# A change to a kernel

A Trainium2 kernel in raw Bass. Each change is traced through the code before it is run; then its result is given, and at the end why.

## The inputs

From the reference program:

~~~python
D_MODEL = 1024
BATCH = 1
SEQ = 256
DEPTH = 4
DEC_BATCH = 8
DEC_SEQ = 1
PAST_LEN = 1024
PAGE_SIZE = 128
N_MIXERS = 3
N_LAYERS_NSA = (DEPTH + 2) // 3
N_LAYERS_HGRN = (DEPTH + 1) // 3
N_LAYERS_SSD = DEPTH // 3
ADA_CHUNKS = 6
NORM_EPS = 1e-6
D_FF = 4 * D_MODEL
NSA_HEADS = 16
NSA_HEAD_DIM = D_MODEL // NSA_HEADS
NSA_KV_HEADS = 4
NSA_GROUP = NSA_HEADS // NSA_KV_HEADS
CMP_STRIDE = 16
CMP_LEN = 2 * CMP_STRIDE
CMP_HIDDEN = 2 * NSA_HEAD_DIM
SEL_BLOCK = 64
SEL_TOP_N = 16
WINDOW = 512
WIN_Q_BLOCK = 128
SEL_Q_BLOCK = 16
NSA_Q_W = NSA_HEADS * NSA_HEAD_DIM
NSA_KV_W = NSA_KV_HEADS * NSA_HEAD_DIM
NSA_IN_W = NSA_Q_W + 6 * NSA_KV_W + 3 * NSA_HEADS
REL_BUCKETS = 32
REL_MAX_DIST = 128
HG_EXPAND = 128
HG_HEADS = D_MODEL // HG_EXPAND
HG_DK = HG_EXPAND
HG_DV = D_MODEL // HG_HEADS
HG_CHUNK = 64
HG_IN_W = 2 * HG_HEADS * HG_DK + 2 * HG_HEADS * HG_DV
SSD_D_INNER = 2 * D_MODEL
SSD_HEAD_DIM = 64
SSD_HEADS = SSD_D_INNER // SSD_HEAD_DIM
SSD_GROUPS = 8
~~~

The reference program's inputs, by name, type and shape:

~~~text
x_prompt: float32 [1, 256, 1024]
x_sample: float32 [8, 1, 1024]
cache_nsa_kv: float32 [2, 80, 128, 4, 4, 64]
cache_nsa_win: float32 [2, 8, 512, 2, 4, 64]
state_hgrn: float32 [1, 8, 8, 128, 128]
state_ssd: float32 [1, 8, 32, 64, 128]
state_ssd_conv: float32 [1, 8, 3, 4096]
page_table: int32 [8, 8]
c_prompt: float32 [1, 1024]
c_sample: float32 [8, 1024]
rel_bias: float32 [32, 16]
hgrn_lower_bounds: float32 [4, 1024]
w_ada: float32 [4, 1024, 6144]
b_ada: float32 [4, 6144]
norm_gains: float32 [4, 4, 1024]
w_mlp_in: float32 [4, 1024, 4096]
w_mlp_out: float32 [4, 4096, 1024]
nsa_w_in: float32 [2, 1024, 2608]
nsa_cmp_pos: float32 [2, 2, 32, 64]
nsa_cmp_w1: float32 [2, 2, 2048, 128]
nsa_cmp_w2: float32 [2, 2, 128, 64]
nsa_w_out: float32 [2, 1024, 1024]
hg_w_in: float32 [1, 1024, 4096]
hg_norm: float32 [1, 128]
hg_w_out: float32 [1, 1024, 1024]
ssd_w_in: float32 [1, 1024, 6176]
ssd_conv_w: float32 [1, 4, 4096]
ssd_conv_b: float32 [1, 4096]
ssd_dt_bias: float32 [1, 32]
ssd_a_log: float32 [1, 32]
ssd_d: float32 [1, 32]
ssd_norm: float32 [1, 2048]
ssd_w_out: float32 [1, 2048, 1024]
~~~

## The kernel

This version passes the check below. Parts that the changes do not touch are left out, as marked.

~~~python
import math
from contextlib import ExitStack
import numpy as np
import concourse.bass as bass
from concourse import mybir
F32 = mybir.dt.float32
I32 = mybir.dt.int32
ALU = mybir.AluOpType
ACT = mybir.ActivationFunctionType
AX = mybir.AxisListType
D = 1024
DT = D // 128
SEQ = 256
NB = 8
# ... lines 15 to 21 left out
PAST = 1024
PAGE = 128
PAGES = PAST // PAGE
N_PHYS = NB * PAGES * 5 // 4
HEADS = 16
KV = 4
HD = 64
GRP = HEADS // KV
CMP = 16
N_CMP_P = SEQ // CMP - 1
N_CMP_S = PAST // CMP - 1
SEL = 64
WIN = 512
BUCKETS = 32
HG_H = 8
# ... lines 37 to 43 left out
ZT = SSD_I // 128
# ... lines 45 to 59 left out
    wide, at = [], {}
    def put(name, a):
        a = np.asarray(a, np.float32).reshape(128, -1)
        at[name] = (sum(x.shape[1] for x in wide), a.shape[1])
# ... lines 64 to 109 left out
        self.sem, self.base, self.given = sem, 0, 0
    def at(self, k):
        return self.base + k
    def on(self, instruction, by=1, times=1):
        self.given += by * times
        return instruction.then_inc(self.sem, by)
    def close(self):
        self.base += self.given
        self.given = 0
def stepper(engine, counter):
    def step(instruction):
        counter.on(instruction)
        engine.wait_ge(counter.sem, counter.at(counter.given))
    return step
def bc(ap, axis, n):
    ap = ap.unsqueeze(axis)
    shape = list(ap.shape)
    shape[axis] = n
    return ap.broadcast_to(shape)
def hybrid_trunk(nc, a, outs, consts, stop=None):
    (y_p, y_s, kv_p, kv_s, win_p, win_s, hg_p, hg_s, ssd_p, ssd_s, conv_p, conv_s) = outs
    ctx = ExitStack()
    with ctx:
# ... lines 133 to 140 left out
        hT = sb("hT", [128, DT, T])
# ... lines 142 to 155 left out
        PS = ctx.enter_context(nc.psum_tensor("PS", [128, 8, 512], F32))
# ... lines 157 to 189 left out
        loaded2 = signal("loaded2")
# ... lines 191 to 200 left out
        given = signal("given")
        taken = signal("taken")
        fetched = [signal(f"fetched{i}") for i in range(4)]
# ... lines 204 to 262 left out
        def stage_prepare():
# ... lines 264 to 269 left out
            relb = P(HEADS, rows=32)
# ... lines 271 to 287 left out
            with nc.Block() as block:
                @block.sync
                def _(sp):
# ... lines 291 to 303 left out
                    sp.wait_ge(loaded2.sem, loaded2.at(16))
# ... lines 305 to 313 left out
                def _(v):
# ... lines 315 to 334 left out
                    for n in range(8):
                        v.wait_ge(aux_ready.sem, aux_ready.at(3 + n))
                        src = PS[:, 4 + n % 4, :].rearrange("p (h t) -> p h t", h=4)
                        dst = mats[:, n // 4, 4 * (n % 4):4 * (n % 4) + 4, :]
# ... lines 339 to 343 left out
                        v.sem_inc(aux_taken.sem, 1)
                        aux_taken.given += 1
                    v.sem_inc(given.sem, 1)
# ... lines 347 to 351 left out
                    v.sem_inc(taken.sem, 1)
# ... lines 353 to 372 left out
                def _(pe):
# ... lines 374 to 394 left out
                    for i in range(2):
                        for n in range(N_CMP_P):
                            w = nar[:, o + n * SEQ + i * 128:o + n * SEQ + (i + 1) * 128]
                            ins = nc.tensor.matmul(PS[:, 5, i * 240 + n * HEADS:i * 240 + (n + 1) * HEADS],
                                                   w, relb, start=True, stop=True)
                    aux_ready.on(ins)
                    pe.wait_ge(loaded2.sem, loaded2.at(48))
# ... lines 402 to 417 left out
        def ada_bias(l, bank, i, first, turn):
            dst = mod[:, l % 2, bass.ds(i * turn + first, 4), :]
            bias = par[:, bass.ds(i * turn + (128 + l * 48 + first), 4)]
# ... lines 421 to 446 left out
        def stage_norm(l, which):
# ... lines 448 to 451 left out
            with nc.Block() as block:
                @block.scalar
                def _(act):
# ... lines 455 to 460 left out
                    if not post:
                        for t in range(DT):
                            act.wait_ge(taken.sem, taken.at(t + 1))
                            nc.scalar.activation(hT[:, t, 0:SEQ], hT[:, t, 0:SEQ], ACT.Identity,
                                                 bias=md[:, part * DT + t, 0:1])
# ... lines 466 to 644 left out
        scores_ready = signal("scores_ready")
        scores_taken = signal("scores_taken")
# ... lines 647 to 649 left out
        pt_ready = signal("pt_ready")
        pt_taken = signal("pt_taken")
        pt_taken2 = signal("pt_taken2")
        out_ready = signal("out_ready")
        out_taken = signal("out_taken")
# ... lines 655 to 659 left out
        tok_rows = row_no[:, 128:256].rearrange("p (r b) -> p r b", r=2)
        cache_rows = a["cache_nsa_kv"].rearrange("l g t r k d -> (l g t r) (k d)")
# ... lines 662 to 713 left out
        def stage_nsa_in(l):
            L = l // 3
# ... lines 716 to 722 left out
            with nc.Block() as block:
# ... lines 724 to 791 left out
                def _(v):
# ... lines 793 to 796 left out
                    for par2 in range(2):
                        for at in range(2):
                            for h in range(2):
                                rows = slice(64 * h, 64 * h + 64)
                                dst = p["qpad"][rows, par2::2, at, par2 * 16 + 8 * at + 4 * h:par2 * 16 + 8 * at + 4 * h + 4]
                                src = p["qT"][rows, at, :, SEQ + par2:T:2].rearrange("p g b -> p b g")
                                nc.vector.tensor_copy(dst, src)
                    for j in range(4):
                        v.wait_ge(pt_ready.sem, pt_ready.at(j + 1))
                        dst = (p["kT_sel"], p["kT_win"])[j // 2]
# ... lines 807 to 809 left out
        def stage_nsa_compress(l):
            L = l // 3
# ... lines 812 to 825 left out
            def compressed(act, n):
                r, g = order[n]
                act.wait_ge(out_ready.sem, out_ready.at(n + 1))
# ... lines 829 to 843 left out
            def regroup(i, h, t):
# ... lines 845 to 847 left out
                dst = xt[64 * t:64 * t + 64, j, :].rearrange("p (a k n) -> p a k n", a=2, k=2)[:, :, h]
                return dst[:, :, 0:R], src[:, :, 0:R]
            with nc.Block() as block:
# ... lines 851 to 856 left out
                def _(pool):
                    for n, (r, g) in enumerate(order):
                        if n >= 2:
                            pool.wait_ge(pt_ready.sem, pt_ready.at(8 * (n - 1)))
# ... lines 861 to 869 left out
                def _(pe):
# ... lines 871 to 876 left out
                    def turn(n, j):
                        i = 8 * n + j
                        R = rows(order[n][1])
                        if i >= 2:
                            pe.wait_ge(pt_taken.sem, pt_taken.at(i - 1))
                            pe.wait_ge(pt_taken2.sem, pt_taken2.at(i - 1))
                        for t in range(2):
                            for at in range(2):
                                o = (2 * t + at) * 128
                                ins = nc.tensor.transpose(PS[:, 4 + i % 2, o:o + R],
                                                          G[0:R, n % 2, 2 * j + t, at * 128:(at + 1) * 128],
                                                          ident[0:R, 0:R])
                        pt_ready.on(ins)
                    def out(n):
                        r, g = order[n]
                        pe.wait_ge(given.sem, given.at(n + 1))
                        if n >= 2:
                            pe.wait_ge(out_taken.sem, out_taken.at(n - 1))
# ... lines 895 to 913 left out
                    pe.wait_ge(fetched[0].sem, fetched[0].at(fc[0]))
                    for j in range(8):
                        turn(0, j)
                    for n, (r, g) in enumerate(order):
                        if n + 1 < len(order):
                            pe.wait_ge(fetched[(n + 1) % 2].sem, fetched[(n + 1) % 2].at(fc[n + 1]))
                        for j in range(8):
                            pe.wait_ge(pt_taken.sem, pt_taken.at(8 * n + j + 1))
# ... lines 922 to 939 left out
                def _(v):
                    v.wait_ge(aux_ready.sem, aux_ready.at(1))
                    aux_taken.on(nc.vector.tensor_copy(p["pos"], PS[:, 6, 0:2]))
                    for i in range(8 * len(order)):
                        v.wait_ge(pt_ready.sem, pt_ready.at(i + 1))
                        for t in range(2):
                            dst, src = regroup(i, 0, t)
# ... lines 947 to 949 left out
                def _(act):
                    def regroups(i0, i1):
                        for i in range(i0, min(i1, 8 * len(order))):
                            act.wait_ge(pt_ready.sem, pt_ready.at(i + 1))
                            for t in range(2):
                                dst, src = regroup(i, 1, t)
# ... lines 956 to 959 left out
                    for n, (r, g) in enumerate(order):
# ... lines 961 to 966 left out
                        given.on(nc.scalar.activation(hid[:, 0:m], PS[:, n % 2, 0:m], ACT.Gelu_apprx_tanh,
                                                      bias=p["pos"][:, r:r + 1]))
                    compressed(act, len(order) - 1)
            end_stage()
        def stage_nsa_prompt(l):
# ... lines 972 to 976 left out
            S = P(2, GRP, 2, 256)
            Sc = P(2, GRP, 16)
            small = P(2, 3, GRP * 3)
            PT = P(GRP, 4, 128)
# ... lines 981 to 984 left out
            with nc.Block() as block:
# ... lines 986 to 991 left out
                def _(pe):
                    def scores(n):
                        k, i = groups[n]
                        rows, nk, at = slice(64 * (k % 2), 64 * (k % 2) + 64), 128 * (i + 1), k // 2
                        if n:
                            pe.wait_ge(scores_taken.sem, scores_taken.at(n))
                        for g in range(GRP):
                            q = p["qT"][rows, at, g, i * 128:(i + 1) * 128]
                            nc.tensor.matmul(PS[:, g, 0:nk], q, p["kT_sel"][rows, at, 0:nk], start=True, stop=True)
                            nc.tensor.matmul(PS[:, g, 256:256 + nk], q, p["kT_win"][rows, at, 0:nk],
                                             start=True, stop=True)
                        if n >= 2:
                            pe.wait_ge(pt_taken.sem, pt_taken.at(5 * (n - 1)))
                        for g in range(GRP):
                            ins = nc.tensor.matmul(PS[:, 4, g * 16:g * 16 + N_CMP_P],
                                                   p["qT"][rows, at, g, i * 128:(i + 1) * 128],
                                                   p["kc_p"][rows, at, :], start=True, stop=True)
                        scores_ready.on(ins)
                    scores(0)
                    scores(1)
                    for n, (k, i) in enumerate(groups):
                        pe.wait_ge(probs_ready.sem, probs_ready.at(n + 1))
                        for g in range(GRP):
                            if g >= 2:
                                pe.wait_ge(pt_taken.sem, pt_taken.at(5 * n + g - 1))
                            for r in range(2):
                                for kt in range(i + 1):
                                    ins = nc.tensor.transpose(
                                        PS[:, 5 + g % 2, (2 * r + kt) * 128:(2 * r + kt + 1) * 128],
                                        S[:, n % 2, g, r, kt * 128:(kt + 1) * 128], ident)
                            pt_ready.on(ins)
                        for g in range(GRP):
                            ins = nc.tensor.transpose(PS[0:N_CMP_P, 4, g * 128:(g + 1) * 128],
                                                      Sc[:, n % 2, g, 0:N_CMP_P], ident)
                        pt_ready.on(ins)
                        if n + 2 < len(groups):
                            scores(n + 2)
                        pe.wait_ge(pt_taken.sem, pt_taken.at(5 * n + 5))
                        if n:
                            pe.wait_ge(out_taken.sem, out_taken.at(n))
                        for g in range(GRP):
# ... lines 1033 to 1035 left out
                            for r in range(2):
                                for kt in range(i + 1):
                                    c0 = (768, 1280)[r] + k * HD
                                    ins = nc.tensor.matmul(o, kv[:, kt, c0:c0 + HD], PT[:, g, 2 * r + kt, :],
                                                           start=False, stop=r == 1 and kt == i)
                        out_ready.on(ins)
                @block.vector
                def _(v):
                    step = stepper(v, dve_step)
                    v.wait_ge(loaded.sem, loaded.at(32))
                    def logits(n):
                        k, i = groups[n]
                        b = n % 2
                        v.wait_ge(scores_ready.sem, scores_ready.at(n + 1))
                        if n >= 2:
                            v.wait_ge(pt_ready.sem, pt_ready.at(5 * (n - 1)))
                        for kt in range(i + 1):
                            src = PS[:, 0:4, :].rearrange("p g (r n) -> p g r n", r=2)[:, :, :, kt * 128:(kt + 1) * 128]
                            m = mats[:, i - kt, 4 * k:4 * k + 4, :]
                            nc.vector.tensor_tensor(S[:, b, :, :, kt * 128:(kt + 1) * 128], src, bc(m, 2, 2), ALU.add)
                        src = PS[:, 4, 0:64].rearrange("p (g n) -> p g n", g=GRP)[:, :, 0:N_CMP_P]
                        step(nc.vector.tensor_tensor(Sc[:, b, :, 0:N_CMP_P], src, bcmp[:, i, 4 * k:4 * k + 4, :], ALU.add))
                        v.sem_inc(scores_taken.sem, 1)
                        scores_taken.given += 1
                        nk = 128 * (i + 1)
                        mx = view(n, 0)
                        nc.vector.tensor_reduce(mx[:, :, 1:3], S[:, b, :, :, 0:nk], AX.X, ALU.max)
                        step(nc.vector.tensor_reduce(mx[:, :, 0:1], Sc[:, b, :, 0:N_CMP_P], AX.X, ALU.max))
# ... lines 1064 to 1066 left out
                    for n, (k, i) in enumerate(groups):
# ... lines 1068 to 1070 left out
                        c = Sc[:, b, :, 0:N_CMP_P]
                        step(nc.vector.tensor_tensor(c, c, bc(cmul[:, i], 1, GRP), ALU.mult))
                        step(nc.vector.tensor_reduce(sums[:, :, 0:1], c, AX.X, ALU.add))
# ... lines 1074 to 1077 left out
                        s = S[:, b, :, :, 0:nk]
                        nc.vector.tensor_tensor(s, s, bc(fac[:, :, 1:3], 3, nk), ALU.mult)
                        probs_ready.on(nc.vector.tensor_tensor(c, c, fac[:, :, 0:1].broadcast_to([128, GRP, N_CMP_P]),
                                                               ALU.mult))
                        for g in range(GRP):
                            v.wait_ge(pt_ready.sem, pt_ready.at(5 * n + g + 1))
                            src = PS[:, 5 + g % 2, :].rearrange("p (r n) -> p r n", r=2)[:, :, 0:nk]
                            dst = PT[:, g, :, :].rearrange("p b n -> p (b n)").rearrange("p (r n) -> p r n", r=2)[:, :, 0:nk]
                            pt_taken.on(nc.vector.tensor_copy(dst, src))
                        v.wait_ge(pt_ready.sem, pt_ready.at(5 * n + 5))
                        pt_taken.on(nc.vector.tensor_copy(PTc[0:N_CMP_P].rearrange("p g n -> p (g n)"),
# ... lines 1089 to 1092 left out
                def _(act):
                    step = stepper(act, act_step)
                    def exps(n):
# ... lines 1096 to 1098 left out
                        for g in range(GRP):
                            for r in range(2):
                                s = S[:, b, g, r, 0:nk]
                                nc.scalar.activation(s, s, ACT.Exp, bias=view(n, 0)[:, g, 1 + r:2 + r],
                                                     accum_out=view(n, 1)[:, g, 1 + r:2 + r])
                            c = Sc[:, b, g, 0:N_CMP_P]
                            ins = nc.scalar.activation(c, c, ACT.Exp, bias=view(n, 0)[:, g, 0:1])
# ... lines 1106 to 1108 left out
                    for n, (k, i) in enumerate(groups):
                        act.wait_ge(out_ready.sem, out_ready.at(n + 1))
                        out_taken.on(nc.scalar.activation(
                            hT[:, 2 * k:2 * k + 2, i * 128:(i + 1) * 128],
                            PS[:, 7, 0:256].rearrange("p (t n) -> p t n", t=2), ACT.Copy))
# ... lines 1114 to 1116 left out
        def stage_nsa_sample(l):
            L = l // 3
# ... lines 1119 to 1121 left out
            kw = P(4, KV * HD)
            ktw = P(2, WIN)
            PT = P(13, 32)
            Sc = P(66, rows=32)
            imp = P(64, rows=32)
            misc = P(64, rows=32)
            gr = P(12, rows=32)
            new = P(2, 32, rows=32)
            pn = P(64, rows=NB)
            gtmp = P(12, 16, rows=32)
            relb = P(2 * HEADS, rows=32)
            assert P.at <= p["rest"].at - 6 * KV * HD
            P = Place(p["rest"].at)
            V = P(2, PAGES, KV * HD)
            vw = P(2, 4, KV * HD)
            K = P(2, PAGES, KV * HD)
            S = P(1026, rows=32)
            Sw = P(514, rows=32)
            oh = P(1090, rows=32)
            KT = mT[:, :, :].rearrange("p t n -> p (t n)")[:, 0:2048].rearrange("p (a n) -> p a n", a=2)
            win = a["cache_nsa_win"]
            o0 = NARROW_AT["past"][0]
            with nc.Block() as block:
                @block.sync
                def _(sp):
# ... lines 1147 to 1174 stand in the diff
                    rows = con("sample_rows", NB).rearrange("p (g r) -> p g r", g=4)
                    for g in range(4):
                        ins = nc.tensor.matmul(PS[0:32, 7, g * 48:(g + 1) * 48], rows[:, g, :], gates[0:NB, 2, :],
                                               start=True, stop=True)
                    aux_ready.on(ins)
                    def turn(b, x):
                        i = 6 * b + x
                        if i >= 2:
                            pe.wait_ge(pt_taken.sem, pt_taken.at(i - 1))
                        if x == 0:
                            pe.wait_ge(fetched[b % 2].sem, fetched[b % 2].at(128 * (b // 2 + 1)))
                        if x == 4:
                            pe.wait_ge(loaded2.sem, loaded2.at(16 * (b + 1)))
                        for j in range(4):
                            if x < 4:
                                src = K[:, b % 2, 4 * (x % 2) + j, (x // 2) * 128:(x // 2 + 1) * 128]
                            else:
                                src = kw[:, j, (x - 4) * 128:(x - 3) * 128]
                            ins = nc.tensor.transpose(PS[:, 5 + i % 2, j * 128:(j + 1) * 128], src, ident)
                        pt_ready.on(ins)
                    def score(b, x):
                        i = 6 * b + x
                        pe.wait_ge(pt_taken.sem, pt_taken.at(i + 1))
                        at = x // 2 if x < 4 else x - 4
                        q = p["qpad"][:, b, at, :]
                        last = b % 2 == 1 and at == 1
                        if x < 4:
# ... lines 1202 to 1232 stand in the diff
                        nc.tensor.transpose(PS[0:N_CMP_S, 4, 384:416], Sc[:, 0:N_CMP_S], ident[0:32, 0:32])
# ... lines 1234 to 1246 stand in the diff
                                                 start=True, stop=False)
                                for j in range(PAGES):
                                    nc.tensor.matmul(o, V[:, b2, j, cv], PT[:, j, c], start=False, stop=False)
                                for j in range(4):
                                    nc.tensor.matmul(o, vw[:, b2, j, cv], PT[:, 8 + j, c], start=False, stop=False)
                                nc.tensor.matmul(o, kv[0:NB, 2, 768 + at * 128:896 + at * 128], pn[:, c],
                                                 start=False, stop=False)
                                ins = nc.tensor.matmul(o, kv[0:NB, 2, 1280 + at * 128:1408 + at * 128],
# ... lines 1255 to 1260 stand in the diff
                    v.wait_ge(aux_ready.sem, aux_ready.at(1))
# ... lines 1262 to 1278 stand in the diff
                        step(nc.vector.reciprocal(sm[:, 0:1], sm[:, 0:1]))
                        imp_ready.on(nc.vector.tensor_scalar_mul(Sc[:, 0:N_CMP_S], Sc[:, 0:N_CMP_S], sm[:, 0:1]))
                        v.wait_ge(aux_ready.sem, aux_ready.at(2 + 2 * g))
                        step(nc.vector.tensor_copy(imp[:, 0:N_CMP_S], PS[0:32, 7, 0:N_CMP_S]))
                        step(nc.vector.tensor_tensor(imp[:, 3:59], imp[:, 4:60], imp[:, 3:59], ALU.add))
                        step(nc.vector.tensor_scalar_mul(imp[:, 3:59], imp[:, 3:59], 0.5))
                        step(nc.vector.tensor_reduce(score, imp[:, 3:59].rearrange("p (s i) -> p s i", i=4), AX.X, ALU.add))
                        step(nc.vector.tensor_reduce(low, score, AX.X, ALU.min))
                        step(nc.vector.tensor_scalar(eq, score, low, None, ALU.is_equal))
# ... lines 1288 to 1304 stand in the diff
                        v.wait_ge(exp_ready.sem, exp_ready.at(2 * g + 2))
                        step(nc.vector.reciprocal(sm[:, 1:3], sm[:, 1:3]))
                        gg = gr[:, 3 * g:3 * g + 3]
                        step(nc.vector.tensor_tensor(fc[:, 1:3], sm[:, 1:3], gg[:, 1:3], ALU.mult))
                        step(nc.vector.tensor_scalar_mul(S[:, 0:1025], S[:, 0:1025], fc[:, 1:2]))
                        step(nc.vector.tensor_scalar_mul(Sw[:, 0:513], Sw[:, 0:513], fc[:, 2:3]))
# ... lines 1311 to 1331 stand in the diff
                        exp_ready.on(nc.scalar.activation(c, c, ACT.Exp, bias=nm[:, 0:1], accum_out=sm[:, 0:1]))
                        act.wait_ge(max_ready.sem, max_ready.at(2 * g + 2))
# ... lines 1334 to 1339 stand in the diff
            n0 = st["used"]
            with nc.Block() as block:
                @block.sync
                def _(sp):
                    stream(sp, 2 * depth)
                @block.tensor
                def _(pe):
                    for h in range(2):
                        for d in range(depth):
                            w = unit(pe, n0 + h * depth + d)
                            for m in range(4):
                                for k in range(8):
                                    ins = nc.tensor.matmul(PS[:, 4 * h + m, 0:T], w[:, k, m * 128:(m + 1) * 128],
                                                           src[:, 8 * d + k, :], start=d == 0 and k == 0,
                                                           stop=d == depth - 1 and k == 7)
                            w_used.on(ins)
                @block.scalar
                def _(act):
                    for h in range(2):
                        act.wait_ge(w_used.sem, n0 + (h + 1) * depth)
                        for m in range(4):
                            nc.scalar.activation(mT[:, 4 * h + m, :], PS[:, 4 * h + m, 0:T], ACT.Copy)
            st["used"] += 2 * depth
            end_stage()
        def mixer_nsa(l):
# ... lines 1365 to 1368 left out
            stage_project(hT, 1)
        def stage_in(l, W, plan_units, take, act_extra=None):
# ... lines 1371 to 1373 left out
            with nc.Block() as block:
# ... lines 1375 to 1380 left out
                def _(pe):
                    n = 0
                    for u, kind in enumerate(plan_units):
                        w = unit(pe, n0 + u)
                        for m in range(per[u]):
                            if n >= 4:
                                pe.wait_ge(mm_taken.sem, mm_taken.at(n - 3))
                            for k in range(8):
                                if kind == "fm":
                                    ins = nc.tensor.matmul(PS[:, n % 4, 0:T], w[:, k, m * 128:(m + 1) * 128],
                                                           hT[:, k, :], start=k == 0, stop=k == 7)
                                else:
                                    r = 128 if m < 2 else NB
                                    ins = nc.tensor.matmul(PS[0:r, n % 4, :], hT[:, k, m * 128:m * 128 + r],
# ... lines 1395 to 1413 left out
        def mixer_hgrn(l):
# ... lines 1415 to 1428 left out
            def take(u, m, ps, rows):
                if u < 2:
                    return nc.scalar.activation(q[:, 4 * u + m, :], ps, ACT.Silu)
                if u < 4:
                    return nc.scalar.activation(f[:, 4 * (u - 2) + m, :], ps, ACT.Sigmoid)
                if u < 6:
                    return nc.scalar.activation(v_tok[0:rows, m, (u - 4) * UC:(u - 3) * UC], ps, ACT.Copy)
                return nc.scalar.activation(g[:, 4 * (u - 6) + m, :], ps, ACT.Silu)
# ... lines 1437 to 1441 left out
            with nc.Block() as block:
                @block.vector
                def _(v):
                    step = stepper(v, dve_step)
                    step(nc.vector.tensor_scalar(om, lower[:, :], -1.0, 1.0, ALU.mult, ALU.add))
                    for h in range(HG_H):
                        step(nc.vector.tensor_scalar(f[:, h, :], f[:, h, :], om[:, h:h + 1], lower[:, h:h + 1],
                                                     ALU.mult, ALU.add))
                    given.on(nc.vector.tensor_scalar(k, f, -1.0, 1.0, ALU.mult, ALU.add))
# ... lines 1451 to 1454 left out
                    for h in range(HG_H):
                        ins = nc.vector.tensor_tensor_scan(cum[:, h, :], ones[:, :], E[:, h, :], 0.0, ALU.mult, ALU.add)
# ... lines 1457 to 1464 left out
                    for n, (m, i) in enumerate(levels):
                        v.wait_ge(exp_ready.sem, exp_ready.at(n + 1))
                        if n >= 2:
                            v.wait_ge(scores_ready.sem, scores_ready.at(4 * (n - 1) - 2))
# ... lines 1469 to 1473 left out
                        v.sem_inc(probs_ready.sem, 1)
# ... lines 1475 to 1477 left out
                        for b in range(2 if i is None else 4):
                            w = b if i is None else 4 * n - 2 + b
                            v.wait_ge(scores_ready.sem, scores_ready.at(w + 1))
# ... lines 1481 to 1483 left out
                            else:
                                ins = nc.vector.copy_predicated(
                                    A[:, b // 2, 4 * (b % 2):4 * (b % 2) + 4, :],
                                    bc(masks[:, i, :], 1, 4).bitcast(I32), src.rearrange("p (h n) -> p h n", h=4))
                            scores_taken.on(ins)
                    for b in range(4):
                        w = 4 * len(levels) - 2 + b
                        v.wait_ge(scores_taken.sem, scores_taken.at(w - 3))
                        v.wait_ge(scores_ready.sem, scores_ready.at(w + 1))
                        scores_taken.on(nc.vector.copy_predicated(
                            A[:, b // 2, 4 * (b % 2):4 * (b % 2) + 4, :], bc(masks[:, 7, :], 1, 4).bitcast(I32),
                            PS[:, w % 8, :].rearrange("p (h n) -> p h n", h=4)))
                    last = cum[:, :, SEQ - 1:SEQ].broadcast_to([128, HG_H, SEQ])
                    max_ready.on(nc.vector.tensor_tensor(E, last, cum, ALU.subtract))
                    v.wait_ge(exp_ready.sem, exp_ready.at(len(levels) + 1))
                    v.wait_ge(out_ready.sem, out_ready.at(1))
                    pt_ready.on(nc.vector.tensor_tensor(E, E, k[:, :, 0:SEQ], ALU.mult))
                @block.scalar
                def _(act):
# ... lines 1503 to 1508 left out
                    act.wait_ge(out_ready.sem, out_ready.at(1))
                    out_taken.on(nc.scalar.activation(hT[:, :, 0:SEQ], PS[:, :, 0:SEQ], ACT.Copy))
                @block.tensor
                def _(pe):
                    for n, (m, i) in enumerate(levels + [(0, 7)]):
# ... lines 1514 to 1518 left out
                        for b in range(2 if i is None else 4):
                            w = b if i is None else 4 * n - 2 + b
                            if w >= 8:
                                pe.wait_ge(scores_taken.sem, scores_taken.at(w - 7))
# ... lines 1523 to 1531 left out
                    pe.wait_ge(scores_taken.sem, scores_taken.at(4 * len(levels) + 2))
# ... lines 1533 to 1544 left out
            S = P(4, NB, 128)
            S_at = P.at
            vm = P(NB, 512, rows=NB)
            with nc.Block() as block:
                @block.sync
                def _(sp):
                    src = a["state_hgrn"][0].rearrange("b h k v -> k h b v")
                    for r in range(2):
                        if r:
                            sp.wait_ge(stored2.sem, stored2.at(64))
                            sp.wait_ge(out_ready.sem, out_ready.at(4))
# ... lines 1556 to 1560 left out
                        dst = hg_s[0].rearrange("b h k v -> k h b v")
# ... lines 1562 to 1573 left out
                def _(pe):
# ... lines 1575 to 1592 left out
                    for h in range(HG_H):
# ... lines 1594 to 1596 left out
                        for x in range(2):
                            i = 2 * h + x
                            if i >= 2:
                                pe.wait_ge(pt_taken.sem, pt_taken.at(i - 1))
# ... lines 1601 to 1607 left out
                def _(v):
# ... lines 1609 to 1618 left out
                    for r in range(2):
                        if r:
                            v.wait_ge(pt_ready.sem, pt_ready.at(8))
# ... lines 1622 to 1626 left out
                        for h in range(4):
                            hh = 4 * r + h
                            for x in range(2):
                                i = 2 * hh + x
                                v.wait_ge(pt_ready.sem, pt_ready.at(i + 1))
# ... lines 1632 to 1637 left out
                                v.sem_inc(pt_taken.sem, 1)
                                pt_taken.given += 1
                            v.sem_inc(given.sem, 1)
                            given.given += 1
                    v.wait_ge(out_ready.sem, out_ready.at(HG_H))
# ... lines 1643 to 1673 left out
        def mixer_ssd(l):
# ... lines 1675 to 1740 left out
            with nc.Block() as block:
                @block.scalar
                def _(act):
                    for t in range(CT):
                        given.on(nc.scalar.activation(xb[:, t, 0:SEQ], raw[:, t, 0:SEQ], ACT.Identity,
                                                      bias=conv_b[:, t:t + 1], scale=conv_w[:, 3, t:t + 1]))
# ... lines 1747 to 1757 left out
                def _(v):
# ... lines 1759 to 1773 left out
                    for t in range(CT):
# ... lines 1775 to 1780 left out
                        v.sem_inc(taken.sem, 1)
# ... lines 1782 to 1839 left out
            with nc.Block() as block:
                @block.tensor
                def _(pe):
                    def products(g):
                        b = 4 * (g % 2)
                        if g >= 2:
                            pe.wait_ge(scores_taken.sem, scores_taken.at(g - 1))
# ... lines 1847 to 1855 left out
                    for g in range(SSD_G):
# ... lines 1857 to 1859 left out
                        if g >= 2:
                            pe.wait_ge(out_taken.sem, out_taken.at(g - 1))
# ... lines 1862 to 1869 left out
                def _(v):
                    step = stepper(v, dve_step)
                    def exponents(g):
                        b, w = 4 * (g % 2), W[g % 2]
                        v.wait_ge(scores_ready.sem, scores_ready.at(g + 1))
                        if g >= 2:
                            v.wait_ge(out_ready.sem, out_ready.at(g - 1))
                        for h in range(4):
                            ps = PS[:, b + 1 + h // 2, (h % 2) * SEQ:(h % 2 + 1) * SEQ]
# ... lines 1879 to 1883 left out
                    def gate(g):
                        v.wait_ge(out_ready.sem, out_ready.at(g + 1))
# ... lines 1886 to 1892 left out
                    for g in range(SSD_G):
                        step(nc.vector.tensor_tensor(cb, PS[:, 4 * (g % 2), 0:384], con("causal_mul"), ALU.mult))
                        v.sem_inc(scores_taken.sem, 1)
# ... lines 1896 to 1918 left out
            S = P(2, ZT, 128)
# ... lines 1920 to 1923 left out
            with nc.Block() as block:
                @block.tensor
                def _(pe):
# ... lines 1927 to 1934 left out
                    for b in range(NB):
                        if b == 0:
                            pe.wait_ge(mm_taken.sem, mm_taken.at(4))
                        if b >= 2:
                            pe.wait_ge(pt_taken.sem, pt_taken.at(b - 1))
# ... lines 1940 to 1950 left out
                def _(sp):
                    sp.wait_ge(mm_ready.sem, mm_ready.at(4))
                    for b in range(NB):
                        if b >= 2:
                            sp.wait_ge(stored2.sem, stored2.at(16 * (b - 1)))
                            sp.wait_ge(pt_taken.sem, pt_taken.at(b - 1))
# ... lines 1957 to 1968 left out
                def _(v):
# ... lines 1970 to 1972 left out
                    for b in range(NB):
                        s = S[:, b % 2]
                        v.wait_ge(state_in[b % 2].sem, state_in[b % 2].at(16 * (b // 2 + 1)))
                        v.wait_ge(pt_ready.sem, pt_ready.at(b + 1))
                        step(nc.vector.tensor_tensor(s, s, hx[:, :, b:b + 1].broadcast_to([128, ZT, 128]), ALU.mult))
                        ps = PS[:, 4 * (b % 2):4 * (b % 2) + 4, :].rearrange("p x n -> p (x n)")
# ... lines 1979 to 1984 left out
                        v.sem_inc(given.sem, 1)
                        given.given += 1
                        step(nc.vector.tensor_tensor(split(tm), split(s), cc, ALU.mult))
                        v.sem_inc(pt_taken.sem, 1)
# ... lines 1989 to 2066 left out
~~~

## The check

Each version is built for the chip and then run in the instruction-level simulator with its race detector on. The run must end, and the outputs must be finite and agree with the reference within bounds. A version can fail by a data race, a semaphore race, a deadlock, NaN or inf, wrong values, a read of memory that it has not written, or a refusal by the build. The simulator fills memory that was never written with NaN and refuses most reads of bytes that still belong to an earlier tile.

## Change 1, to the kernel above

~~~diff
--- before.py
+++ after.py
@@ -1147,28 +1147,41 @@
                     loaded.on(sp.dma_start(oh, consts[1][:, o0:o0 + 1090]), 16)
                     for i in range(2):
                         loaded.on(sp.dma_start(relb[:, i * HEADS:(i + 1) * HEADS], a["rel_bias"]), 16)
-                    for b in range(NB):
-                        if b:
-                            sp.wait_ge(pt_ready.sem, pt_ready.at(6 * b))
-                        loaded2.on(sp.dma_start(kw, win[L, b, :, 0].rearrange("(i p) k d -> p i (k d)", p=128)), 16)
-                        if b >= 2 and b % 2 == 0:
-                            sp.wait_ge(out_ready.sem, out_ready.at(b // 2))
-                        fetched_w.on(sp.dma_start(vw[:, b % 2], win[L, b, :, 1].rearrange("(i p) k d -> p i (k d)", p=128)), 16)
+                    def window(r, b):
+                        src = win[L, b, :, r].rearrange("(i p) k d -> p i (k d)", p=128)
+                        if r == 0:
+                            loaded2.on(sp.dma_start(kw, src), 16)
+                        else:
+                            fetched_w.on(sp.dma_start(vw[:, b % 2], src), 16)
+                    for g in range(-1, 4):
+                        if g < 3:
+                            for b in (2 * g + 2, 2 * g + 3):
+                                if b:
+                                    sp.wait_ge(pt_ready.sem, pt_ready.at(6 * b))
+                                window(0, b)
+                        if g >= 1:
+                            sp.wait_ge(out_ready.sem, out_ready.at(g))
+                        if g >= 0:
+                            window(1, 2 * g)
+                            window(1, 2 * g + 1)
                 @block.gpsimd
                 def _(pool):
-                    for b in range(NB):
-                        if b >= 2:
-                            pool.wait_ge(pt_ready.sem, pt_ready.at(6 * (b - 1)))
+                    def fetch(r, b):
                         for j in range(PAGES):
-                            fetched[b % 2].on(pool.indirect_dma_start(
-                                K[:, b % 2, j, :], None, cache_rows,
-                                bass.IndirectOffsetOnAxis(ap=tok_rows[:, 0, b * PAGES + j:b * PAGES + j + 1], axis=0)), 16)
-                        if b >= 2 and b % 2 == 0:
-                            pool.wait_ge(out_ready.sem, out_ready.at(b // 2))
-                        for j in range(PAGES):
-                            fetched[2 + b % 2].on(pool.indirect_dma_start(
-                                V[:, b % 2, j, :], None, cache_rows,
-                                bass.IndirectOffsetOnAxis(ap=tok_rows[:, 1, b * PAGES + j:b * PAGES + j + 1], axis=0)), 16)
+                            fetched[2 * r + b % 2].on(pool.indirect_dma_start(
+                                (K, V)[r][:, b % 2, j, :], None, cache_rows,
+                                bass.IndirectOffsetOnAxis(ap=tok_rows[:, r, b * PAGES + j:b * PAGES + j + 1], axis=0)), 16)
+                    fetch(0, 0)
+                    fetch(0, 1)
+                    for g in range(4):
+                        if g < 3:
+                            for b in (2 * g + 2, 2 * g + 3):
+                                pool.wait_ge(pt_ready.sem, pt_ready.at(6 * (b - 2) + 4))
+                                fetch(0, b)
+                        if g:
+                            pool.wait_ge(out_ready.sem, out_ready.at(g))
+                        fetch(1, 2 * g)
+                        fetch(1, 2 * g + 1)
                 @block.tensor
                 def _(pe):
                     pe.wait_ge(loaded.sem, loaded.at(48))
@@ -1202,31 +1215,35 @@
                             return nc.tensor.matmul(PS[0:32, x % 2, :], q, KT[:, at, (x % 2) * 512:(x % 2 + 1) * 512],
                                                     start=False, stop=last)
                         return nc.tensor.matmul(PS[0:32, 2, :], q, ktw[:, at, :], start=False, stop=last)
-                    for g in range(4):
+                    def bias(g):
                         if g:
                             pe.wait_ge(scores_taken.sem, scores_taken.at(g))
-                        rb = relb
                         for bank, c0, n in ((0, 0, 512), (1, 512, 512), (2, 512, 512), (3, 1024, 66)):
-                            nc.tensor.matmul(PS[0:32, bank, 0:n], rb, oh[:, c0:c0 + n], start=True, stop=False)
-                        for b in (2 * g, 2 * g + 1):
-                            for at in range(2):
-                                q = p["qpad"][:, b, at, :]
-                                last = b % 2 == 1 and at == 1
-                                nc.tensor.matmul(PS[0:32, 3, 0:N_CMP_S], q, p["kc_s"][:, at, b, :], start=False, stop=False)
-                                nc.tensor.matmul(PS[0:32, 3, 64:65], q, p["kT_sel"][:, at, SEQ + b:SEQ + b + 1],
-                                                 start=False, stop=False)
-                                nc.tensor.matmul(PS[0:32, 3, 65:66], q, p["kT_win"][:, at, SEQ + b:SEQ + b + 1],
-                                                 start=False, stop=last)
-                            turn(b, 0)
-                            for x in range(6):
-                                if x < 5:
-                                    turn(b, x + 1)
-                                ins = score(b, x)
-                        scores_ready.on(ins)
+                            nc.tensor.matmul(PS[0:32, bank, 0:n], relb, oh[:, c0:c0 + n], start=True, stop=False)
+                    def scores(b):
+                        for at in range(2):
+                            q = p["qpad"][:, b, at, :]
+                            last = b % 2 == 1 and at == 1
+                            nc.tensor.matmul(PS[0:32, 3, 0:N_CMP_S], q, p["kc_s"][:, at, b, :], start=False, stop=False)
+                            nc.tensor.matmul(PS[0:32, 3, 64:65], q, p["kT_sel"][:, at, SEQ + b:SEQ + b + 1],
+                                             start=False, stop=False)
+                            nc.tensor.matmul(PS[0:32, 3, 65:66], q, p["kT_win"][:, at, SEQ + b:SEQ + b + 1],
+                                             start=False, stop=last)
+                        turn(b, 0)
+                        for x in range(6):
+                            if x < 5:
+                                turn(b, x + 1)
+                            ins = score(b, x)
+                        if b % 2:
+                            scores_ready.on(ins)
+                    def importance(g):
                         pe.wait_ge(imp_ready.sem, imp_ready.at(g + 1))
                         aux_ready.on(nc.tensor.matmul(PS[0:32, 7, 0:N_CMP_S], con("group_sum", 32), Sc[:, 0:N_CMP_S],
                                                       start=True, stop=True))
+                    def weights(g):
                         pe.wait_ge(probs_ready.sem, probs_ready.at(g + 1))
+                        if g:
+                            pe.wait_ge(out_taken.sem, out_taken.at(g))
                         for j in range(12):
                             src = S[:, j * 128:(j + 1) * 128] if j < 8 else Sw[:, (j - 8) * 128:(j - 7) * 128]
                             nc.tensor.transpose(PS[:, 4, j * 32:(j + 1) * 32], src, ident[0:32, 0:32])
@@ -1234,13 +1251,14 @@
                         rs = con("row_sample", 32).rearrange("p (g b) -> p g b", g=4)
                         aux_ready.on(nc.tensor.matmul(PS[0:NB, 7, 128:192], rs[:, g, :], new.rearrange("p a n -> p (a n)"),
                                                       start=True, stop=True))
+                    def output(g):
                         pe.wait_ge(aux_taken.sem, aux_taken.at(g + 1))
                         for f in (2, 3):
                             pe.wait_ge(fetched[f].sem, fetched[f].at(128 * (g + 1)))
                         pe.wait_ge(fetched_w.sem, fetched_w.at(32 * (g + 1)))
                         for at in range(2):
                             for b2 in range(2):
-                                o = PS[:, 7, 256 + (at * 2 + b2) * 8:264 + (at * 2 + b2) * 8]
+                                o = PS[:, 4, 416 + (at * 2 + b2) * 8:424 + (at * 2 + b2) * 8]
                                 c = slice(b2 * 16 + 8 * at, b2 * 16 + 8 * at + 8)
                                 cv = slice(at * 128, (at + 1) * 128)
                                 nc.tensor.matmul(o, p["vc_s"][0:N_CMP_S, 2 * g + b2, cv], PT[0:N_CMP_S, 12, c],
@@ -1255,6 +1273,20 @@
                                                        pn[:, 32 + b2 * 16 + 8 * at:32 + b2 * 16 + 8 * at + 8],
                                                        start=False, stop=True)
                         out_ready.on(ins)
+                    bias(0)
+                    scores(0)
+                    scores(1)
+                    for g in range(4):
+                        importance(g)
+                        if g:
+                            output(g - 1)
+                        if g < 3:
+                            bias(g + 1)
+                            scores(2 * g + 2)
+                        weights(g)
+                        if g < 3:
+                            scores(2 * g + 3)
+                    output(3)
                 @block.vector
                 def _(v):
                     step = stepper(v, dve_step)
@@ -1262,17 +1294,28 @@
                     step(nc.vector.tensor_tensor(gtmp, PS[0:32, 7, 0:192].rearrange("p (a h) -> p a h", a=12),
                                                  bc(con("pick_head", 32), 1, 12), ALU.mult))
                     step(nc.vector.tensor_reduce(gr, gtmp, AX.X, ALU.add))
+                    def output_taken(g):
+                        v.wait_ge(out_ready.sem, out_ready.at(g + 1))
+                        o = PS[:, 4, 416:448].rearrange("p (a b h) -> p a b h", a=2, b=2)
+                        for h in range(2):
+                            for q in range(2):
+                                src = o[64 * h:64 * h + 64, :, :, 4 * h + q:4 * h + q + 3:2]
+                                dst = hT[64 * q:64 * q + 64, :, SEQ + 2 * g:SEQ + 2 * g + 2]\
+                                    .rearrange("p (a t) b -> p a b t", a=2)[:, :, :, 2 * h:2 * h + 2]
+                                ins = nc.vector.tensor_copy(dst, src)
+                        out_taken.on(ins)
                     for g in range(4):
-                        for i in range(12 * g, 12 * g + 12):
-                            x = i % 6
-                            v.wait_ge(pt_ready.sem, pt_ready.at(i + 1))
-                            dst = KT[:, x // 2, (x % 2) * 512:(x % 2 + 1) * 512] if x < 4 else ktw[:, x - 4, :]
-                            pt_taken.on(nc.vector.tensor_copy(dst, PS[:, 5 + i % 2, :]))
                         v.wait_ge(scores_ready.sem, scores_ready.at(g + 1))
-                        step(nc.vector.tensor_copy(Sc, PS[0:32, 3, 0:66]))
+                        nc.vector.tensor_copy(Sc, PS[0:32, 3, 0:66])
+                        nc.vector.tensor_copy(S[:, 0:1024], PS[0:32, 0:2, :].rearrange("p b n -> p (b n)"))
+                        step(nc.vector.tensor_copy(Sw[:, 0:512], PS[0:32, 2, :]))
+                        v.sem_inc(scores_taken.sem, 1)
+                        scores_taken.given += 1
                         nm, sm, fc = misc[:, 0:3], misc[:, 4:7], misc[:, 8:11]
                         low, eq, drop, top = misc[:, 12:13], misc[:, 16:30], misc[:, 32:46], misc[:, 13:14]
                         score = misc[:, 48:62]
+                        nc.vector.tensor_copy(S[:, 1024:1025], Sc[:, 64:65])
+                        nc.vector.tensor_copy(Sw[:, 512:513], Sc[:, 65:66])
                         step(nc.vector.tensor_reduce(nm[:, 0:1], Sc[:, 0:N_CMP_S], AX.X, ALU.max))
                         max_ready.on(nc.vector.tensor_scalar_mul(nm[:, 0:1], nm[:, 0:1], -1.0))
                         v.wait_ge(exp_ready.sem, exp_ready.at(2 * g + 1))
@@ -1288,17 +1331,8 @@
                         step(nc.vector.tensor_tensor(eq, eq, con("block_no", 32), ALU.mult))
                         step(nc.vector.tensor_reduce(top, eq, AX.X, ALU.max))
                         step(nc.vector.tensor_scalar(drop, con("block_no", 32), top, NEG, ALU.is_equal, ALU.mult))
-                        ps = PS[0:32, 0:2, :].rearrange("p b n -> p (b n)")
-                        step(nc.vector.tensor_tensor(S[:, 64:960].rearrange("p (s n) -> p s n", n=64),
-                                                     ps[:, 64:960].rearrange("p (s n) -> p s n", n=64),
-                                                     bc(drop, 2, 64), ALU.add))
-                        nc.vector.tensor_copy(S[:, 0:64], ps[:, 0:64])
-                        nc.vector.tensor_copy(S[:, 960:1024], ps[:, 960:1024])
-                        nc.vector.tensor_copy(S[:, 1024:1025], Sc[:, 64:65])
-                        nc.vector.tensor_copy(Sw[:, 512:513], Sc[:, 65:66])
-                        step(nc.vector.tensor_copy(Sw[:, 0:512], PS[0:32, 2, :]))
-                        v.sem_inc(scores_taken.sem, 1)
-                        scores_taken.given += 1
+                        rivals = S[:, 64:960].rearrange("p (s n) -> p s n", n=64)
+                        step(nc.vector.tensor_tensor(rivals, rivals, bc(drop, 2, 64), ALU.add))
                         step(nc.vector.tensor_reduce(nm[:, 1:2], S[:, 0:1025], AX.X, ALU.max))
                         step(nc.vector.tensor_reduce(nm[:, 2:3], Sw[:, 0:513], AX.X, ALU.max))
                         max_ready.on(nc.vector.tensor_scalar_mul(nm[:, 1:3], nm[:, 1:3], -1.0))
@@ -1311,21 +1345,23 @@
                         step(nc.vector.tensor_scalar_mul(Sc[:, 0:N_CMP_S], Sc[:, 0:N_CMP_S], gg[:, 0:1]))
                         step(nc.vector.tensor_scalar_mul(new[:, 0, :], ident[0:32, 0:32], S[:, 1024:1025]))
                         probs_ready.on(nc.vector.tensor_scalar_mul(new[:, 1, :], ident[0:32, 0:32], Sw[:, 512:513]))
+                        if g:
+                            output_taken(g - 1)
                         v.wait_ge(aux_ready.sem, aux_ready.at(3 + 2 * g))
                         nc.vector.tensor_copy(PT[:, 0:12, :].rearrange("p j n -> p (j n)"), PS[:, 4, 0:384])
                         nc.vector.tensor_copy(PT[0:N_CMP_S, 12, :], PS[0:N_CMP_S, 4, 384:416])
                         aux_taken.on(nc.vector.tensor_copy(pn, PS[0:NB, 7, 128:192]))
-                        v.wait_ge(out_ready.sem, out_ready.at(g + 1))
-                        o = PS[:, 7, 256:288].rearrange("p (a b h) -> p a b h", a=2, b=2)
-                        for h in range(2):
-                            for q in range(2):
-                                src = o[64 * h:64 * h + 64, :, :, 4 * h + q:4 * h + q + 3:2]
-                                dst = hT[64 * q:64 * q + 64, :, SEQ + 2 * g:SEQ + 2 * g + 2]\
-                                    .rearrange("p (a t) b -> p a b t", a=2)[:, :, :, 2 * h:2 * h + 2]
-                                step(nc.vector.tensor_copy(dst, src))
+                    output_taken(3)
                 @block.scalar
                 def _(act):
+                    def keys(g):
+                        for i in range(12 * g, 12 * g + 12):
+                            x = i % 6
+                            act.wait_ge(pt_ready.sem, pt_ready.at(i + 1))
+                            dst = KT[:, x // 2, (x % 2) * 512:(x % 2 + 1) * 512] if x < 4 else ktw[:, x - 4, :]
+                            pt_taken.on(nc.scalar.activation(dst, PS[:, 5 + i % 2, :], ACT.Copy))
                     nm, sm = misc[:, 0:3], misc[:, 4:7]
+                    keys(0)
                     for g in range(4):
                         act.wait_ge(max_ready.sem, max_ready.at(2 * g + 1))
                         c = Sc[:, 0:N_CMP_S]
@@ -1334,6 +1370,8 @@
                         nc.scalar.activation(S[:, 0:1025], S[:, 0:1025], ACT.Exp, bias=nm[:, 1:2], accum_out=sm[:, 1:2])
                         exp_ready.on(nc.scalar.activation(Sw[:, 0:513], Sw[:, 0:513], ACT.Exp, bias=nm[:, 2:3],
                                                           accum_out=sm[:, 2:3]))
+                        if g < 3:
+                            keys(g + 1)
             end_stage()
         fetched_w = signal("fetched_w")
         def stage_project(src, depth):
~~~

### Trace

1. The diff, in order.
 - Sync: `window(r, b)` splits kw (loaded2) from vw (fetched_w), regrouped over g = -1..3.
 - Pool: `fetch(r, b)` splits K (fetched[0..1]) from V (fetched[2..3]). The K wait becomes `pt_ready.at(6 * (b - 2) + 4)`.
 - PE: one loop becomes bias, scores, importance, weights and output, skewed by a group. The output moves from bank 7 256:288 to bank 4 416:448, and `weights` gains an out_taken wait.
 - DVE: the KT/ktw copies leave. Banks 0-3 are copied to Sc, S and Sw at once, followed by scores_taken. The drop add works in place on S. `output_taken` comes a group later and increments out_taken.
 - ACT: `keys(g)` writes KT/ktw and increments pt_taken.

2. PE order, unrolled: bias0, scores0, scores1; importance0, bias1, scores2, weights0, scores3; importance1, output0, bias2, scores4, weights1, scores5; importance2, output1, bias3, scores6, weights2, scores7; importance3, output2, weights3; output3.

3. Sync, by hand. kw(0) is free and kw(1) waits pt_ready 6. Then kw(2) at 12, kw(3) at 18, vw(0), vw(1); kw(4) at 24, kw(5) at 30, out_ready 1, vw(2), vw(3); kw(6) at 36, kw(7) at 42, out_ready 2, vw(4), vw(5); out_ready 3, vw(6), vw(7). Can vw(0) arrive too late for output0? It needs pt_ready 18, given in scores2, well before output0. vw(2) needs 30 (scores4) and out_ready 1 (output0), both ahead of output1. kw(6) queues behind out_ready 1, already given before scores6. The last pair needs only output2. No cycle here.

4. Does one wait mix two fills? vw of group g+1 is issued only after out_ready g+1, which follows PE's wait for fetched_w 32*(g+1). kw(b) is issued after turn 5 of sample b-1, which itself followed loaded2 16*b. Each count belongs to one set of transfers and is waited in full; the Trainium skill's DMA page says that an intermediate count does not tell which bytes landed.

5. Pool, by hand. K(0), K(1); pt_ready 4, K(2); 10, K(3); V(0), V(1); 16, K(4); 22, K(5); out_ready 1, V(2), V(3); 28, K(6); 34, K(7); out_ready 2, V(4), V(5); out_ready 3, V(6), V(7). Is 4 rather than 6 enough to overwrite K slot 0? `if x < 4: src = K[...]`, otherwise kw; turns 0 to 3 give pt_ready 1 to 4, each on its last transpose. All K reads are counted. K(2) adds to fetched[0] only after turn(0,0) passed its 128. V slots are refilled after out_ready of their readers. For output1, pool stands at out_ready 1, already given, so V(2) goes out in time.

6. KT and ktw on ACT. `turn` i writes bank 5+i%2 after pt_taken i-1; ACT reads it after pt_ready i+1 and gives pt_taken i+1; `score` waits for that. May ACT overwrite a KT slot still being read? turn(b,0) follows score(b-1,5) on PE, and the Trainium skill's TensorE page has matmuls finish in program order, so pt_ready for sample b implies the old reads ended. ScalarE may read PSUM and write SBUF; the operand shapes are those DVE used.

7. Deadlock with ACT now on two jobs? ACT: keys(0) needs pt_ready 1..12 (scores0, scores1). Then max_ready 1, max_ready 2, then keys(1) for 13..24. PE in scores2 stalls at pt_taken 13 until the exps of group 0 are done; those need max_ready 2, hence aux_ready 2 from importance0, which precedes scores2. weights0 waits probs_ready 1, needing exp_ready 2, given before keys(1). scores3 follows. For group 1, DVE needs scores_ready 2, so keys(1) finishes; importance1 gives aux_ready 4; max_ready 4 follows without waiting for output0. DVE then waits out_ready 1 after probs_ready 2; output0 needs aux_taken 1, from the previous trip, and precedes weights1. The middle and last trips repeat this; after g = 3 there is no keys, and output3 needs only aux_taken 4 and its loads.

8. Banks 0-3. Three copies are issued, the third is stepped, then scores_taken rises. VectorE is strict FIFO, so the third's completion covers the other two. bias(g+1) waits scores_taken g+1 before its `start=True`. Between scores(2g+2) and scores(2g+3) weights(g) writes banks 4 and 7 only, so the open sums in banks 0-3 keep their bits: `first_mm` clears a single bank, per the skill's PSUM page.

9. S, Sw and Sc are now rewritten early in trip g+1. Does weights(g) still read them? Its transposes precede scores(2g+3), whose last matmul gives scores_ready g+2, the wait in front of the copies. Safe. ACT's exps ended before exp_ready 2g+2, awaited in trip g. The in-place `rivals` add follows stepped instructions, so S 64:960 is settled; S column 1024 comes from the settled Sc, and the reduction over 0:1025 follows further steps. The arithmetic is unchanged: scores plus drop on 64:960.

10. Bank 4. Columns: 12*32 = 384, Sc's transpose 384:416, outputs 416+4*8 = 448, inside 512. output(g) waits aux_taken g+1, placed after DVE's two PT copies, so DVE has left the bank. weights(g) waits out_taken g, on the last of four copies in output_taken(g-1). No PE write meets a DVE read. Each of the four output groups finishes before the next start clears bits, and completed data stays.

11. PT, pn and new. DVE rewrites PT and pn after output_taken(g-1), hence after out_ready g. `new` is rewritten in trip g after aux_ready 3+2(g-1), which is carried by the matmul that read it.

12. Bank 7. importance(g+1) waits imp_ready g+2, later in DVE order than the pn copy. weights writes 128:192 after probs_ready, later than the imp copy. aux_ready runs 1, 2, 3, 4, 5...: importance gives 2+2g, weights 3+2g, matching DVE's waits since output never increments it.

13. hT columns: output_taken writes separate columns per g; nothing printed reads them in this stage. The unstepped four copies write disjoint places.

14. No fault stood. The riskiest new access is the deferred read of bank 4 416:448 beside the next transposes, closed by `pe.wait_ge(out_taken.sem, out_taken.at(g))`. The left-out lines bear on none of these points. The forecast is a pass.

Verdict before the run: it passes the check (chance of passing: 90 in 100).

### Result

The version passed the check.

## Why change 1 passed

A near version deadlocked:

~~~text
DeadlockException: Deadlock detected!
simulate(): machine quiescent with 52 timeline(s) still parked — deadlock:
  core 0 I-3763: parked on SemWait { wait: SyncWait { sync_type: semaphore, id: 138, ant_name: Some("out_ready"), wait_mode: sem_ge_imm, wait_value: Some(19), wait_reg: None }, receive_overhead_ns: 0 }
  core 0 I-3981: parked on SemWait { wait: SyncWait { sync_type: semaphore, id: 138, ant_name: Some("out_ready"), wait_mode: sem_ge_imm, wait_value: Some(19), wait_reg: None }, receive_overhead_ns: 8 }
[cut]
~~~

From that version to this one:

~~~diff
--- before.py
+++ after.py
@@ -1148,11 +1148,21 @@
                     for i in range(2):
                         loaded.on(sp.dma_start(relb[:, i * HEADS:(i + 1) * HEADS], a["rel_bias"]), 16)
-                    for b in range(NB):
-                        if b:
-                            sp.wait_ge(pt_ready.sem, pt_ready.at(6 * b))
-                        loaded2.on(sp.dma_start(kw, win[L, b, :, 0].rearrange("(i p) k d -> p i (k d)", p=128)), 16)
-                        if b >= 2 and b % 2 == 0:
-                            sp.wait_ge(out_ready.sem, out_ready.at(b // 2))
-                        fetched_w.on(sp.dma_start(vw[:, b % 2], win[L, b, :, 1].rearrange("(i p) k d -> p i (k d)", p=128)), 16)
+                    def window(r, b):
+                        src = win[L, b, :, r].rearrange("(i p) k d -> p i (k d)", p=128)
+                        if r == 0:
+                            loaded2.on(sp.dma_start(kw, src), 16)
+                        else:
+                            fetched_w.on(sp.dma_start(vw[:, b % 2], src), 16)
+                    for g in range(-1, 4):
+                        if g < 3:
+                            for b in (2 * g + 2, 2 * g + 3):
+                                if b:
+                                    sp.wait_ge(pt_ready.sem, pt_ready.at(6 * b))
+                                window(0, b)
+                        if g >= 1:
+                            sp.wait_ge(out_ready.sem, out_ready.at(g))
+                        if g >= 0:
+                            window(1, 2 * g)
+                            window(1, 2 * g + 1)
                 @block.gpsimd
                 def _(pool):
~~~

The easiest break was the sync queue. PE now runs `importance(1)` before `output(0)`. `importance(1)` waits on an `imp_ready` that DVE gives only after `scores_ready` 2, so after `scores(3)`. `turn(3, 4)` waits `loaded2.at(16 * (b + 1))` = 64, the fourth kw load. So kw(3) must not sit behind a wait on the first output.

The new loop keeps it right: trip g = 0 issues `window(0, b)` for b = 2 and 3, and only trip g = 1 reaches `sp.wait_ge(out_ready.sem, out_ready.at(g))`. Later, kw(6) and kw(7) queue behind out_ready 1, which `output(0)` gives before `scores(4)`.

The near version kept the old loop. At b = 2 it issued kw(2), then waited `out_ready.at(b // 2)` = at(1), with kw(3) behind it. That closes a cycle: kw(3), `scores(3)`, `importance(1)`, `output(0)`, out_ready 1, kw(3). The message fits: I-3763 and I-3981 are both parked on `out_ready` at 19, which would be at(1) with a base of 18. They are likely the sync and Pool waits, since Pool passes pt_ready 22 and then waits at(1). In the kernel before the change, each group's output preceded the next group's scores, so the same loop was safe. The deciding rule, waits taken in queue order, is borne out by code and message.

On a chip. No chip run of this version is shown, and a pass in the simulator leaves that open.

The trace in hindsight. The forecast was right. Step 3 decided it: it lists kw(3) at 18 ahead of out_ready 1, and says kw(6) stands behind an out_ready 1 "already given before scores6", which recounts correctly. It put its question to vw(0) and vw(2) and never spelled out that `output(0)` depends on kw(3), though its printed order settles that. Step 14 named bank 4 as the riskiest access; the near version's run points to the sync order. The result settles, for the simulator, the ACT double duty of step 7 and the bank sharing of steps 8, 10 and 12. Step 14's word on the left-out lines was a guess.

To carry over. When a change delays a group's output past the next group's scores, check each in-order load queue for a load those scores need that is queued behind a wait on that output.
